# A change to a kernel

A Trainium2 kernel in Tile. Each change is traced through the code before it is run; then its result is given, and at the end why.

## The inputs

From the reference program:

~~~python
D_MODEL = 1024
BATCH = 1
SEQ = 512
DEPTH = 1
CHUNK = 64
LEFT_CHUNKS = 8
BAND = (LEFT_CHUNKS + 1) * CHUNK
N_HEADS = 8
HEAD_DIM = 64
ATTN_W = N_HEADS * HEAD_DIM
CONV_W = D_MODEL // 2
CONV_K = 3
MAX_REL_PAST = 256
NUM_REL = (CHUNK - 1) + MAX_REL_PAST + 1
PLE_DIM = 256
N_GROUPS = 4
EXPERTS_PER_GROUP = 8
N_EXPERTS = N_GROUPS * EXPERTS_PER_GROUP
TOP_K = 2
D_EXPERT = 512
BLK = 128
EPS = 1e-6
IN_WIDTHS = [ATTN_W, ATTN_W, ATTN_W, CONV_W, CONV_W, CONV_W, D_MODEL, D_MODEL]
IN_TOTAL = sum(IN_WIDTHS)
SPLITS = [int(v) for v in np.cumsum(IN_WIDTHS)[:-1]]
DEPTH_2 = 2
N_META = 16
N_A_LAYERS = DEPTH_2 // 2
N_B_LAYERS = DEPTH_2 - N_A_LAYERS
POOL_WINDOWS = (2, 4, 8, 16)
N_POOL_GROUPS = len(POOL_WINDOWS)
POOL_GROUP_DIM = D_MODEL // N_POOL_GROUPS
N_Q_HEADS = D_MODEL // HEAD_DIM
N_KV_HEADS = max(1, N_Q_HEADS // 8)
GROUP = N_Q_HEADS // N_KV_HEADS
ATTN_DIM = N_Q_HEADS * HEAD_DIM
KV_DIM = N_KV_HEADS * HEAD_DIM
WINDOW = 128
BLOCK = 128
N_BUCKETS = 32
def setup_inputs(seed=0):
    out = dict(first_inputs(seed))
    for name, value in second_inputs(seed + 1).items():
        if name != "x":
            out[name + "_2"] = value
    return out
def setup_inputs(seed=0):
    import zlib
    import numpy as np
    out = dict(_drawn_inputs(seed))
    spreads = {}
    factors = {'g_q': 6.283,
     'g_k': 4.637,
     'b_group': 41.143,
     'b_router': 3.684,
     'g_ple': 30.944,
     'b_ple_gate': 32.838,
     'b_k_2': 51.991,
     'b_q_2': 5.808,
     'sinks_2': 8.0}
    for name, (base, spread) in spreads.items():
        noise = np.random.default_rng([zlib.crc32(name.encode()), seed]).standard_normal(out[name].shape)
        drawn = base * np.exp(spread * noise) if base else spread * noise
        out[name] = __import__('jax').numpy.asarray(drawn.astype(out[name].dtype))
    for name, factor in factors.items():
        out[name] = (out[name] * factor).astype(out[name].dtype)
    return out
~~~

## The kernel

This version passes the check below. Parts that the changes do not touch are left out, as marked.

~~~python
import math
from collections import deque
from contextlib import ExitStack
import numpy as np
import concourse.bass as bass
import concourse.tile as tile
from concourse import mybir
from concourse.masks import make_identity
F32 = mybir.dt.float32
F32R = mybir.dt.float32r
F16 = mybir.dt.float16
BF16 = mybir.dt.bfloat16
I32 = mybir.dt.int32
AF = mybir.ActivationFunctionType
OP = mybir.AluOpType
AX = mybir.AxisListType
P = 128
D = 1024
# ... lines 19 to 41 left out
        self.net, self.nc, self.ats = net, net.nc, ats
# ... lines 43 to 61 left out
class Block:
    def __init__(self, net, pool, rows, j, si, y2):
        self.net, self.nc, self.pool = net, net.nc, pool
        self.rows, self.j, self.si, self.y2 = rows, j, si, y2
# ... lines 66 to 85 left out
    def down(self, f0, w, n=2):
        if f0 == 0:
            self.py = self.net.acc()
        for fc in range(f0, f0 + n):
            for hf in range(2):
                self.nc.tensor.matmul(self.py[SL * hf:SL * hf + SL], self.hT[:, fc],
                                      w(fc - f0, slice(512 * hf, 512 * hf + 512)), start=fc == 0, stop=fc == 3)
# ... lines 93 to 100 left out
class Net:
    def __init__(self, ctx, tc, a):
# ... lines 103 to 109 left out
        self.wp = pool("wp", 1)
# ... lines 111 to 115 left out
        self.ident = c.tile([P, P], F32, name="ident")
        make_identity(nc, self.ident)
# ... lines 118 to 122 left out
    def rows(self):
        x = []
        for _ in range(2):
# ... lines 126 to 132 left out
    def tmp(self, name="tmp"):
        self.n_ += 1
        return self.ps.tile([P, 512], F32, tag="tmp", bufs=2, name=f"{name}{self.n_}")
    def col(self, src, name):
# ... lines 137 to 143 left out
        raw = self.wp.tile([P, U], F32, tag="raw", bufs=2, name=f"raw{self.n_}")
        raw = raw[:, :ra * rb]
# ... lines 146 to 151 left out
    def pair(self, tag="wide"):
        return [self.slab8(tag).bitcast(F32R).rearrange("p (a b) -> p a b", a=4) for _ in range(2)]
    def conv(self, w, i):
        raw, (ra, rb), step, parts = w
# ... lines 156 to 161 left out
    def weight(self, src, shape):
        return self.cut(self.load(src, shape))
    def cut(self, w):
        for i in range(len(w[3])):
            self.conv(w, i)
        return self.parts(w)
    def parts(self, w):
        return lambda r, cs=slice(None): [x[:, r % w[2], cs] for x in w[3][r // w[2]]]
# ... lines 170 to 172 left out
    def high(self, hi, x):
        self.nc.scalar.activation(hi, x, AF.Copy)
# ... lines 175 to 181 left out
    def rstd(self, ss, rows, n, eps=True, out=None):
        r = self.small.tile([P, 8], F32, tag="rstd", bufs=8, name="rstd")[:rows, :n] if out is None else out
        if eps:
            self.nc.gpsimd.tensor_tensor(r, ss, self.eps[:rows, :n], OP.add)
            ss = r
        self.nc.gpsimd.tensor_tensor(r, ss, self.mhalf[:rows, :n], OP.pow)
        return r
    def rstd_row(self, x, rows, junk):
        ss = self.small.tile([P, 1], F32, tag="ss", name="ss")
        self.nc.scalar.activation(junk[:rows], x, AF.Square, scale=1.0 / 32.0, accum_out=ss[:rows])
        return self.rstd(ss[:rows], rows, 1)
    def gain(self, pool, src, rows=P, tag="gain", bufs=2):
        self.n_ += 1
        g = pool.tile([P, D], F32, tag=tag, bufs=bufs, name=f"gain{self.n_}")
        self.nc.sync.dma_start(g[:rows], bcast(src, rows))
        return g
    def to_feature(self, x, rows, to, col):
        nc = self.nc
        for q in range(2):
            ps = self.tmp()
            v = ps.rearrange("p (a b) -> p a b", a=4)
            for j in range(4):
                kc = 4 * q + j
                nc.tensor.transpose(v[:, j, :rows], x[:rows, kc * P:(kc + 1) * P], self.ident[:rows, :rows])
            self.split(*[y[:, :, col:col + rows] for y in to[q]], v[:, :, :rows])
    def mixer(self):
        nc, tc, a = self.nc, self.tc, self.a
        nT2 = [self.pair() for _ in range(2)]
        nT = lambda kc, cs=slice(None): [x[:, kc % 4, cs] for x in nT2[kc // 4]]
# ... lines 211 to 213 left out
        with tc.tile_pool(name="mx_e", bufs=2, reuse_waits="tile") as pe:
            row, ones = pe.tile([1, D], F32, name="row", bufs=1), pe.tile([1, P], F32, name="ones", bufs=1)
            nc.sync.dma_start(row, a["g_mix"].rearrange("(o d) -> o d", o=1))
            nc.vector.memset(ones, 1.0)
            gm = [self.acc() for _ in range(2)]
            for t in range(NT):
                nc.sync.dma_start(self.h[t], a["x"][t * P:(t + 1) * P, :])
                if t == 0:
                    first = self.load(w_in[:, 0:4, 0:512], (4, 512))
                    for hf in range(2):
                        nc.tensor.matmul(gm[hf], ones, row[:, 512 * hf:512 * hf + 512], start=True, stop=True)
# ... lines 225 to 228 left out
                for hf in range(2):
                    cs = slice(512 * hf, 512 * hf + 512)
                    nc.vector.scalar_tensor_tensor(xn[:, cs], self.h[t][:, cs], r, gm[hf], op0=OP.mult, op1=OP.mult)
                self.to_feature(xn, P, nT2, t * P)
        at = ExitStack()
        pa = at.enter_context(tc.tile_pool(name="mx_a", bufs=2, reuse_waits="tile"))
        bb = pa.tile([P, 3, 512], F32, name="bb", bufs=1)
        nc.sync.dma_start(bb, bcast(a["b_in"][0:1536].rearrange("(a b) -> a b", a=3), P))
        gq = pa.tile([P, 2], F32, name="gq", bufs=1)
        for j, nm in enumerate(("g_q", "g_k")):
            for s in range(2):
                nc.sync.dma_start(gq[64 * s:64 * s + 64, j:j + 1], a[nm].rearrange("(a b) -> a b", b=1))
        gqs = pa.tile([P, 2], F32, name="gqs", bufs=1)
        nc.vector.tensor_scalar(gqs[:, 0:1], gq[:, 0:1], 0.125, None, op0=OP.mult)
        nc.vector.tensor_copy(gqs[:, 1:2], gq[:, 1:2])
# ... lines 244 to 252 left out
        def tok_group(c0, halves=None, first=None):
            ps = [self.acc() for _ in range(NT)]
            for u in range(2):
                w = first if first and u == 0 else self.load(w_in[:, 4 * u:4 * u + 4, c0:c0 + 512], (4, 512))
                w = self.cut(w)
                n = 4 if first and u == 0 else 2
                for j0 in range(0, 4, n):
                    for t in range(NT):
                        for j in range(j0, j0 + n):
                            kc = 4 * u + j
                            self.mm3(ps[t], nT(kc, slice(t * P, (t + 1) * P)), w(j), kc == 0, kc == KC - 1)
                if u == 0 and halves:
                    for f in halves:
                        f()
            return ps
        def qk(j, dst, ps):
            x4 = pa.tile([P, NT, S], F32, tag="PT", name="x4", bufs=2)
            out = []
            for t in range(NT):
# ... lines 272 to 274 left out
                nc.scalar.activation(sq, x, AF.Square, scale=0.125)
                ss = self.small.tile([P, 8], F32, tag="ss8", name="ss8")
                nc.vector.tensor_reduce(ss, sq.rearrange("p (h d) -> p h d", h=8), AX.X, OP.add)
                r = self.rstd(ss, P, 8)
                x3 = x.rearrange("p (h d) -> p h d", h=8)
                nc.vector.tensor_tensor(x3, x3, r[:, :, None].to_broadcast([P, 8, 64]), OP.mult)
                def turn(t=t, x=x):
                    pst = self.tmp()
                    for c in range(4):
                        nc.tensor.transpose(pst[:, c * P:(c + 1) * P], x[:, c * P:(c + 1) * P], self.ident)
                    nc.scalar.activation(dst[:, :, t * P:(t + 1) * P], pst.rearrange("p (c q) -> p c q", c=4),
                                         AF.Copy, scale=gqs[:, j:j + 1])
                out.append(turn)
            return out
        qs = qk(0, qT, tok_group(0, first=first))
        nc.sync.dma_start(bin_f, a["b_in"].rearrange("(c p) -> p c", p=P))
        ks = qk(1, kT, tok_group(512, qs))
        bias0 = self.biases(pa, 0)
        vs = tok_group(1024, ks)
        later = deque()
        conv = self.short_conv(pa, w_in, nT, cw, bin_f, yc, later)
        next(conv)
        for t, ps in enumerate(vs):
# ... lines 298 to 304 stand in the diff
        at.close()
        self.pr = self.front.enter_context(tc.tile_pool(name="moe", bufs=1, reuse_waits="tile"))
        self.n2 = [self.pr.tile([P, D], F32, name=f"n2_{t}") for t in range(NT)]
        self.rt = self.front.enter_context(tc.tile_pool(name="rt", bufs=1, reuse_waits="tile"))
        self.mx = ExitStack()
        pm = self.mx.enter_context(tc.tile_pool(name="mx_m", bufs=1, reuse_waits="tile"))
        mT = self.mT = [pm.tile([P, KC, S], F32R, name=f"mT{i}") for i in range(2)]
        w_pa = a["w_pa"].rearrange("(kc p) n -> p kc n", p=P)
        w_pc = a["w_pc"].rearrange("(kc p) n -> p kc n", p=P)
        for g in range(4):
# ... lines 315 to 320 left out
            for nm, c0, bc in (("a", 3072, 24), ("c", 4096, 32)):
                w = self.weight(w_in[:, :, c0 + 256 * g:c0 + 256 * (g + 1)], (8, 256))
                for m in range(2):
                    ps = self.acc()
                    for kc in range(KC):
                        self.mm3(ps, w(kc, slice(m * P, (m + 1) * P)), nT(kc),
# ... lines 327 to 331 left out
            for nm, wsrc, src in (("a", w_pa, ya), ("c", w_pc, yc)):
                w = self.weight(wsrc[:, :, 256 * g:256 * (g + 1)], (4, 256))
                for m in range(2):
                    ps = self.acc()
                    for kc in range(4):
                        self.mm3(ps, w(kc, slice(m * P, (m + 1) * P)), [x[:, kc] for x in src],
# ... lines 338 to 342 left out
    def short_conv(self, pa, w_in, nT, cw, bin_f, yc, later):
# ... lines 344 to 360 left out
        def end(g, m, ps):
            k = 2 * g + m
            y = st["cg"][:, m]
            nc.vector.scalar_tensor_tensor(y, ps, bin_f[:, 16 + k:17 + k], y, op0=OP.add, op1=OP.mult)
            self.split(yc[0][:, k], yc[1][:, k], y)
        groups = [(c0 + 256 * g, f, g) for g in range(2) for c0, f in ((2560, gate), (1536, taps), (2048, end))]
        load = lambda i: self.load(w_in[:, :, groups[i][0]:groups[i][0] + 256], (8, 256))
        raw = [load(0), load(1)]
        self.cut(raw[0])
        def cut(i, m):
            self.conv(raw[i], m)
            if m and i + 1 < len(groups):
                raw.append(load(i + 1))
        yield
        for i, (_, f, g) in enumerate(groups):
            w = self.parts(raw[i])
            for m in range(2):
                ps = self.acc()
                for kc in range(KC):
                    self.mm3(ps, w(kc, slice(m * P, (m + 1) * P)), nT(kc), kc == 0, kc == KC - 1)
                    if i + 1 < len(groups) and kc == 0:
                        later.append(lambda i=i, m=m: cut(i + 1, m))
# ... lines 383 to 385 left out
    def biases(self, pa, c):
        out = [pa.tile([P, 512], F32, tag="bias", name="bias", bufs=4) for _ in range(2)]
# ... lines 388 to 390 left out
    def heads_and_conv(self, pa, conv, later, bias0, qT, kT, vt, ya):
        nc = self.nc
        V = nc.vector
        units = [(c, t) for c in range(4) for t in reversed(range(NT))]
        bias, PT, held = {0: bias0}, {}, {}
# ... lines 396 to 398 left out
        def scores(c, t):
            n = P * (t + 1)
            ps = [self.acc() for _ in range(2)]
            for j in range(2):
                rows = slice(64 * j, 64 * j + 64)
                nc.tensor.matmul(ps[j][:, :n], qT[rows, c, t * P:(t + 1) * P], kT[rows, c, :n], start=True, stop=True)
            mx = self.small.tile([P, 8], F32, tag="mx", name="mx")
            s = [pa.tile([P, 512], F32, tag="s", name="s", bufs=4) for _ in range(2)]
# ... lines 407 to 413 left out
            held[c, t] = s, mx
        def norm(c, t):
            n = P * (t + 1)
            s, mx = held[c, t]
# ... lines 418 to 420 left out
        def turn(c, t):
            n = P * (t + 1)
            s, _ = held.pop((c, t))
            if t == NT - 1:
                PT[c] = [pa.tile([P, NT, S], F32, tag="PT", name="PT", bufs=2) for _ in range(2)]
            for j in range(2):
                ps = self.tmp()
                for kb in range(t + 1):
                    nc.tensor.transpose(ps[:, kb * P:(kb + 1) * P], s[j][:, kb * P:(kb + 1) * P], self.ident)
# ... lines 430 to 438 left out
        def steps(n):
            for _ in range(n):
                next(conv, None)
        def flush():
            if later:
                later.popleft()()
        for i, (c, t) in enumerate(units + [(4, NT - 1)]):
# ... lines 446 to 448 left out
            if c < 4:
# ... lines 450 to 452 left out
                scores(c, t)
# ... lines 454 to 463 left out
        while later:
            later.popleft()()
        assert next(conv, None) is None
    def head(self):
# ... lines 468 to 471 left out
        ps = [self.acc() for _ in range(NT)]
# ... lines 473 to 507 left out
    def logit_rows(self, t):
        nT = self.nT[:, t % 2]
        for q in range(2):
            ps = self.tmp()
# ... lines 512 to 569 left out
        before = pe.tile([P, P], BF16, name="before", bufs=1)
        nc.vector.tensor_scalar(before, iof, 0.0, None, op0=OP.is_gt)
        ones = pe.tile([P, P], BF16, name="ones", bufs=1)
        nc.vector.memset(ones, 1.0)
        slot = self.slot = pr.tile([P, SL], F32, name="slot", bufs=1)
        nc.gpsimd.iota(slot, pattern=[[1, SL]], base=1, channel_multiplier=0, allow_small_or_imprecise_dtypes=True)
# ... lines 576 to 584 left out
        self.ones, self.before, self.rank = ones, before, rank
    def route(self):
        nc, pe, pr, lg, rank = self.nc, self.rt, self.pr, self.lg, self.rank
        ones, before, slot, tokv = self.ones, self.before, self.slot, self.tokv
        V, G = nc.vector, nc.gpsimd
# ... lines 590 to 645 left out
        at = self.at = pr.tile([P, NT, N_E], F32, name="at", bufs=1)
# ... lines 647 to 680 left out
        V.scalar_tensor_tensor(dd, e2, 1.0, den, op0=OP.add, op1=OP.mult)
# ... lines 682 to 695 left out
        V = self.nc.vector
# ... lines 697 to 699 left out
        V.tensor_scalar(f, x, 0.0, 8192.0, op0=OP.is_equal, op1=OP.mult)
        V.tensor_scalar(f, f, self.half, None, op0=OP.add)
        V.scalar_tensor_tensor(si, x, 2.0, f, op0=OP.mult, op1=OP.add)
    def place(self, at):
        self.n_ += 1
        nm = f"ew{self.n_}"
        if at in ("wide", "wide2"):
            return [self.slab8(at)]
        if at == "cut":
            return [self.wp.tile([P, U // 2], F32, tag=tag, bufs=4, name=f"{nm}{tag}") for tag in ("whi", "wlo")]
        pool, tag, n = {"y": (self.keep, "y", 4 * L2), "h": (self.keep, "h", 2 * D), "raw": (self.wp, "raw", U)}[at]
        return [pool.tile([P, n], F32, tag=tag, bufs=2, name=nm)[:, :U]]
    def moe(self):
# ... lines 713 to 730 left out
        held, free = deque(), {}
# ... lines 732 to 871 left out
        V = nc.vector
# ... lines 873 to 937 left out
            self.tail.pool = es.enter_context(self.tc.tile_pool(name="rest", bufs=1, reuse_waits="tile"))
# ... lines 939 to 941 left out
class Clock:
    LAG, GRAIN = 0.14, 16
    def __init__(self):
        self.at, self.floor, self.cur = {}, 0.0, 0.0
        self.tiles, self.rings = {}, {}
    def reset(self):
        self.at, self.floor, self.cur = {}, 0.0, 0.0
# ... lines 949 to 953 left out
    def add(self, t, bufs=None):
# ... lines 955 to 963 left out
        self.tiles[t.name] = np.full((2, n // self.GRAIN + 1), free)
    def part(self, x):
# ... lines 966 to 969 left out
        row = dims[0][0] or 1
# ... lines 971 to 973 left out
        at = np.array([x.offset % row if row > 1 else 0])
# ... lines 975 to 995 left out
        self.at[eng] = end = t + dur
# ... lines 997 to 1030 left out
class Engine:
    def __init__(self, real, name, clock):
        self.real, self.name, self.clock, self.ident = real, name, clock, None
# ... lines 1034 to 1042 left out
    def warm(self, a):
        c, ident = self.clock, self.ident
        wait = c.start("tensor", a[1:], []) - c.start("tensor", [], a[:1])
        if wait > IDLE:
            out = a[0][:, :P]
            for _ in range(int(WARM * wait / 0.107)):
# ... lines 1049 to 1052 left out
        self.real, self.bufs, self.clock = real, bufs, clock
    def tile(self, *a, bufs=None, **k):
        bufs = bufs or self.bufs
# ... lines 1056 to 1066 left out
    def __init__(self, t, rows, at=0):
# ... lines 1068 to 1071 left out
        p, k, cs = at
# ... lines 1073 to 1083 left out
class Stream:
    RING, RAW = 4, 2
    def __init__(self, net, nc, clock):
        self.net, self.nc, self.pool, self.clock = net, nc, net.wp, clock
        self.units, self.order = [], []
        self.raw, self.left, self.live, self.ready = {}, {}, {}, {}
        self.todo = deque()
        self.n_load = self.n_conv = self.n_take = self.n_free = self.low = 0
    def unit(self, src, ra, rb, by="row", fix=None):
        n = -(-ra * rb // (U // 2))
        cut = []
# ... lines 1095 to 1121 left out
        for _ in range(n):
# ... lines 1123 to 1127 left out
    def fill(self):
        c = self.clock
        while self.todo:
            eng, key, _ = self.todo[0]
# ... lines 1132 to 1137 left out
        raw = self.pool.tile([P, U], F32, tag="raw", bufs=self.RAW, name=f"raw{u}")
        self.raw[u] = raw[:, :ra * rb].rearrange("p (a b) -> p a b", a=ra)
        self.nc.sync.dma_start(self.raw[u], src)
        self.ready["raw", u] = self.clock.cur
    def conv(self, j):
        u, (rs, cs) = self.order[j]
        high, low = self.units[u][3] or (self.net.high, self.net.low)
        at = [rs.start] if self.units[u][3] else None
        a, b = rs.stop - rs.start, cs.stop - cs.start
        t = []
        def cut(k0, k1):
            return [x[:, k0:k1] for x in t] + [self.raw[u][:, rs.start + k0:rs.start + k1, cs]] + (
                [rs.start + k0] if at else [])
# ... lines 1151 to 1157 left out
        def lo(k0, k1):
            low(*cut(k0, k1))
# ... lines 1160 to 1170 left out
    def take(self, n):
        out = []
        for _ in range(n):
            while self.n_take not in self.live:
# ... lines 1175 to 1178 left out
    def free(self, parts):
        for p in parts:
            assert self.live.pop(self.n_free) is p
            self.n_free += 1
        self.pump()
class Rest:
    def __init__(self, net, out):
        self.net, self.tc, self.a, self.out = net, net.tc, net.a, out
        self.clock = Clock()
        self.nc = Timed(net.nc, self.clock)
        self.V = self.nc.vector
        self.n_ = 0
        self.sides, self.blocked = [], {}
        self.done = {}
        self.rings, self.n_acc, self.held = {}, 0, None
# ... lines 1194 to 1196 left out
        self.halves = [slice(0, 256), slice(256, L2)]
# ... lines 1198 to 1207 left out
    def mark(self, key):
        self.done[key] = self.clock.cur
# ... lines 1210 to 1212 left out
    def step_side(self):
        e = min(self.sides)
        self.sides.remove(e)
# ... lines 1216 to 1220 left out
        else:
            e[0] = self.clock.cur
            if isinstance(r, tuple) and r not in self.done:
                self.blocked.setdefault(r, []).append(e)
            else:
                e[0] = max(e[0], self.done[r]) if isinstance(r, tuple) else e[0] + (r or 0.0)
                self.sides.append(e)
        self.clock.cur = was
    def turn(self):
        if self.st.low:
            self.st.fill()
        while self.sides and min(self.sides)[0] <= self.clock.now and (
                self.held is None or self.n_acc - self.held <= 4):
# ... lines 1234 to 1238 left out
    def main(self, *gens):
        for g in gens:
            self.clock.cur = self.clock.now
            for _ in g:
                self.turn()
    def until(self, *what):
        while not all(k in self.done for k in what):
            self.clock.floor = max(self.clock.now, min(self.sides)[0])
            self.turn()
        self.clock.floor = max([self.clock.floor] + [self.done[k] for k in what])
# ... lines 1249 to 1252 left out
    def claim(self, tag, bufs):
        ring = self.rings.setdefault(tag, deque())
        if len(ring) == bufs:
            while not ring[0]:
                self.step_side()
            ring.popleft()
        ring.append([])
        return ring[-1]
    def room(self, tag, bufs, n=1):
        ring = self.rings.setdefault(tag, deque())
        while not all(list(ring)[:max(0, len(ring) + n - bufs)]):
            yield 0.3
    def acc(self):
        place = self.claim("acc", 6)
        self.n_acc += 1
        return self.net.acc(), place.append
    def tmp(self):
        place = self.claim("tmp", 2)
        return self.net.tmp(), place.append
    def main_acc(self):
        if self.held is None:
            self.held = self.n_acc
        ps, place = self.acc()
        place(True)
# ... lines 1277 to 1279 left out
    def tile(self, tag, bufs, shape, dt=F32):
        self.n_ += 1
        return self.pool.tile(shape, dt, tag=tag, bufs=bufs, name=f"{tag}_{self.n_}")
    def big(self):
        return self.tile("big", 2, [P, D])
    def row(self):
        return self.tile("row", 2, [P, 512])
    def act(self):
        return [self.tile(f"act{i}", 2, [P, 4 * L2], F32R) for i in range(2)]
    def act4(self, halves=False):
        if halves:
# ... lines 1291 to 1297 left out
    def gain(self, src):
        g, was = self.tile("gain", 3, [P, D]), self.clock.cur
        self.nc.sync.dma_start(g, bcast(src, P))
        self.clock.cur = was
        return g
    def square(self, x, rows):
        s = self.net.small.tile([P, 1], F32, tag="sq", bufs=12, name="sq")
        junk = self.tile("junk", 1, [P, D], BF16)
        self.nc.scalar.activation(junk[:rows, :x.shape[1]], x, AF.Square, scale=1.0 / 32.0, accum_out=s[:rows])
        return s
    def post_add(self, parts, rows, hs, g, ends=()):
        V = self.V
        sums = [self.square(x, rows) if s is None else s for _, x, s in parts]
# ... lines 1311 to 1313 left out
        r = self.net.rstd(s[:rows], rows, 1, eps=False)
        yield
        for cs, x, _ in parts:
            V.scalar_tensor_tensor(x, x, r, g[:rows, cs], op0=OP.mult, op1=OP.mult)
            V.tensor_tensor(hs[:rows, cs], x, hs[:rows, cs], OP.add)
# ... lines 1319 to 1324 left out
    def out_rows(self, t, y, s0, s1, g):
        rows, h = slice(t * P, (t + 1) * P), self.net.h[t]
        yield
        self.V.scalar_tensor_tensor(s0, s0, EPS, s1, op0=OP.add, op1=OP.add)
        r = self.net.rstd(s0, P, 1, eps=False)
        self.V.tensor_tensor(y[:, 512:], y[:, 512:], g[:, 512:], OP.mult)
        yield
        for hf in range(2):
            cs = slice(512 * hf, 512 * hf + 512)
# ... lines 1334 to 1336 left out
    def pre(self, tile, g):
        hs, rows, col = tile
        s = self.square(hs[:rows], rows)
        yield
        r = self.net.rstd(s[:rows], rows, 1)
        yield
        yield from self.room("dg", 2)
        place = self.claim("dg", 2)
        dg = self.tile("dg", 2, [P, P])
        self.V.tensor_scalar(dg[:rows, :rows], self.net.ident[:rows, :rows], r, None, op0=OP.mult)
        yield
        for q in range(2):
            yield from self.room("tmp", 2)
            v, end = self.tmp()
            v = v.rearrange("p (a b) -> p a b", a=4)
            for j in range(4):
                kc = 4 * q + j
                self.nc.tensor.matmul(v[:, j, :rows], hs[:rows, kc * P:(kc + 1) * P], dg[:rows, :rows],
                                      start=True, stop=True)
            yield
            x = [y[:, 4 * q:4 * q + 4, col:col + rows] for y in self.x]
            if g is None:
                yield from self.cut(*x, v[:, :, :rows])
            else:
                c = [g[:, 4 * q + j:4 * q + j + 1] for j in range(4)]
                for j in range(4):
                    self.nc.scalar.activation(x[0][:, j], v[:, j, :rows], AF.Copy, scale=c[j])
                yield
                for j in range(4):
                    self.V.scalar_tensor_tensor(x[1][:, j], v[:, j, :rows], c[j], x[0][:, j].bitcast(F32),
                                                op0=OP.mult, op1=OP.subtract)
# ... lines 1368 to 1373 stand in the diff
        self.net.low(hi, lo, x)
    def chain(self, ps, steps):
        n = len(steps)
        for i, (l, r) in enumerate(steps):
            self.mm3(ps, l, r, i == 0, i == n - 1)
            yield
    def plan_rows(self, w, fix=None):
        src = w.rearrange("(kc p) n -> p kc n", p=P)
        for hf in range(2):
# ... lines 1383 to 1385 left out
    def combine(self, y2):
# ... lines 1387 to 1395 left out
        for t in range(NT):
# ... lines 1397 to 1399 left out
            for q in range(2):
                if q and t:
                    yield ("n", t - 1)
                cs = slice(512 * q, 512 * q + 512)
# ... lines 1404 to 1410 left out
    def features(self, t):
        h = self.net.h[t]
        s = self.square(h, P)
        for q in range(2):
            yield from self.room("tmp", 2)
            v, end = self.tmp()
            v = v.rearrange("p (a b) -> p a b", a=4)
            for j in range(4):
                self.nc.tensor.transpose(v[:, j], h[:, (4 * q + j) * P:(4 * q + j + 1) * P], self.net.ident)
            yield
            yield from self.cut(*[x[:, 4 * q:4 * q + 4, t * P:(t + 1) * P] for x in self.x], v)
            end(True)
        self.nc.tensor.ident = self.net.ident
        self.net.rstd(s, P, 1, out=self.rg[:, t:t + 1])
        self.mark(("n", t))
        yield
    def gate(self, then):
        for hf in range(2):
            self.until(("n", 0))
            w = []
            for ts in ((0,), (1,), (2, 3)) if hf == 0 else ((0,), (1,), (2,), (3,)):
                self.until(*[("n", t) for t in ts])
                self.held = self.n_acc
                banks = [self.acc() for _ in ts]
                for kc in range(KC):
                    if len(w) <= kc // 2:
                        w += self.st.take(1)
                    for t, (ps, _) in zip(ts, banks):
# ... lines 1439 to 1443 left out
                self.held = None
                for t, (ps, end) in zip(ts, banks):
                    self.side(self.gate_out(t, hf, ps, end))
                    if hf:
                        then(t)
    def gate_out(self, t, hf, ps, end):
        cs = slice(512 * hf, 512 * hf + 512)
# ... lines 1451 to 1459 left out
        end(True)
        self.mark(("h", t, hf))
    def pool_weights(self):
        a = self.a
        g = self.gpool
        sc = self.gain(a["pool_scale"])
        raw = [self.big().rearrange("p (a b) -> p a b", a=4) for u in range(2)]
# ... lines 1467 to 1471 left out
        for u, x in enumerate(raw):
            for k in range(4):
# ... lines 1474 to 1477 left out
                if k % 2:
                    yield
                    yield from self.cut(*[y[:, c - 1:c + 1] for y in w], x[:, k - 1:k + 1])
# ... lines 1481 to 1483 left out
    def bands(self):
        own, other = [self.tile("kt", 2, [P, L2]) for _ in range(2)]
        self.nc.sync.dma_start(own[:, :4 * P], self.a["bands"][:, :4 * P])
        self.nc.sync.dma_start(other[:, :192], self.a["bands"][:, 4 * P:])
        cut = lambda x, c, n, rows=P: x[:rows, c:c + 4 * n].rearrange("p (a b) -> p a b", a=4)
        self.own, self.tail = cut(own, 0, P), cut(other, 0, 16)
        self.mt, self.mo = cut(other, 64, 16, 16), cut(other, 128, 16, 16)
    def pool_tile(self, tile, prev, before, gains):
        nc, V = self.nc, self.V
        hs, rows, col = tile
# ... lines 1494 to 1496 left out
        else:
            yield ("h", col // P, 1)
            yield ("begun",)
        if before is not None:
            yield ("b", before)
        s = self.square(hs[:rows], rows)
        yield
        r = self.net.rstd(s[:rows], rows, 1)
        yield
        n = rows + 16 if col != S - P else rows
        slab = self.slab()
        own = slab[:rows, :4 * n].rearrange("p (a b) -> p a b", a=4)
        over = self.state[col] = slab[:, 640:768].rearrange("p (a b) -> p a b", a=KC)
# ... lines 1510 to 1513 left out
        if prev is not None:
            yield ("b" if prev == S else "c", prev)
        if meta:
            place = self.claim("row", 2)
            x = self.tile("row", 2, [P, 512], F32R)
# ... lines 1519 to 1522 left out
        for k0, k1 in ((0, 3), (3, 6), (6, 8)):
            yield from self.room("acc", 6)
            ps, end = self.acc()
            v = ps[:, :(k1 - k0) * n].rearrange("p (a b) -> p a b", a=k1 - k0)
            for k in range(k0, k1):
                nc.tensor.matmul(v[:, k - k0], hs[:rows, k * P:(k + 1) * P], own[:, k // 2], start=True, stop=True)
            yield
            if prev is not None:
# ... lines 1531 to 1538 left out
            end(True)
        yield
        self.mark(("b", col))
# ... lines 1542 to 1545 left out
        for q in range(2):
            yield from self.room("acc", 6)
            ps, end = self.acc()
            ends.append(end)
# ... lines 1550 to 1554 left out
            parts.append((slice(512 * q, 512 * q + 512), ps[:rows], None))
        self.mark(("c", col))
        if meta:
            place.append(True)
        yield
        yield from self.post_add(parts, rows, hs, gains[0], ends=ends)
        yield from self.pre(tile, gains[1])
        self.mark(("f0", col))
    def plan_up(self, lay, f):
        wgu = self.a["w_gate_up"][lay].rearrange("(kc p) n -> p kc n", p=P)
        self.st.add(self.st.unit(wgu[:, :, f * P:(f + 2) * P], KC, 256, "col"),
                    self.st.unit(wgu[:, :, D_FF + f * P:D_FF + (f + 2) * P], KC, 256, "col"))
    def up(self, f0, f1, cols, act):
        for f in range(f0, f1):
            if f not in act:
                new = self.act4(halves=not self.wide)
# ... lines 1571 to 1574 left out
            for cs in cols:
                n = cs.stop - cs.start
                self.held = self.n_acc
                pss = []
                for w in (wg, wu):
                    pss.append(self.acc())
                    yield from self.chain(pss[-1][0][:, :n], [([x[:, kc] for x in w], [x[:, kc, cs] for x in self.x])
                                                              for kc in range(KC)])
                if cs is cols[-1]:
                    self.st.free(ws)
                self.held = None
# ... lines 1586 to 1588 left out
    def up_out(self, pss, A, cs, n, key):
        (g, g_end), (u, u_end) = pss
        yield from self.room("row", 2)
        place = self.claim("row", 2)
        sl = self.row()[:, :n]
# ... lines 1594 to 1599 left out
        yield from self.cut(*[x[:, cs] for x in A], sl)
        place.append(True)
        self.mark(key)
    def reach(self, act, f, cs):
        keys = [k for c, k in act["keys", f] if c.start < cs.stop and cs.start < c.stop and k not in self.done]
        if keys:
            self.until(*keys)
    def plan_down(self, lay, f0, f1):
        wdn = self.a["w_down"][lay].rearrange("(fc p) n -> p fc n", p=P)
        for dq in range(4):
            self.st.add(self.st.unit(wdn[:, f0:f1, 256 * dq:256 * dq + 256], f1 - f0, 256, "col"))
    def down(self, f0, f1, cols, act, yT, first):
        for c in range(KC):
            w, = self.st.take(1)
            for cs in cols:
# ... lines 1615 to 1619 left out
                if cs is cols[-1]:
# ... lines 1621 to 1626 left out
                self.held = None
# ... lines 1628 to 1633 left out
    def down_tokens(self, f0, f1, act, yt, first, last):
        for hf in range(2):
            cs = slice(512 * hf, 512 * hf + 512)
            nh = (f1 - f0) // 2
            by_tile = last is not None and hf == 1
            ps = {} if by_tile else {t: self.main_acc() for t in range(NT)}
            def step(t, i, w):
                for k in range(2):
                    f = f0 + 2 * i + k
                    ts = slice(t * P, (t + 1) * P)
# ... lines 1644 to 1646 left out
            def end(t):
                y = yt[t // 2][:, :2 * D].rearrange("p (a b) -> p a b", a=2)[:, t % 2]
                if first:
                    self.nc.scalar.copy(y[:, cs], ps[t])
                else:
                    self.V.tensor_tensor(y[:, cs], ps[t], y[:, cs], OP.add)
                if by_tile or t == NT - 1:
                    self.held = None
                if last is not None:
                    last(t, y, hf)
            if by_tile:
                ws = self.st.take(nh)
                for t in range(NT):
# ... lines 1660 to 1663 left out
                    end(t)
                self.st.free(ws)
            else:
                for i in range(nh):
                    w, = self.st.take(1)
                    for t in range(NT):
                        step(t, i, w)
                        yield
                        if i == nh - 1:
                            end(t)
                    self.st.free([w])
    def to_window(self, tile, yT, g):
        hs, rows, col = tile
        parts, ends = [], []
        for q in range(2):
            yield from self.room("acc", 6)
            ps, end = self.acc()
            ends.append(end)
            y = yT[q].rearrange("p (a b) -> p a b", a=4)
            for j in range(4):
                self.nc.tensor.transpose(ps[:rows, j * P:(j + 1) * P], y[:, j, col:col + rows], self.net.ident)
# ... lines 1685 to 1691 stand in the diff
            gain = lambda k: getattr(self, name)[:, r0 + k:r0 + k + 1]
            def high(hi, x, k0):
                for k in range(x.shape[1]):
                    self.nc.scalar.activation(hi[:, k], x[:, k], AF.Copy, scale=gain(k0 + k))
            def low(hi, lo, x, k0):
                for k in range(x.shape[1]):
                    self.V.scalar_tensor_tensor(lo[:, k], x[:, k], gain(k0 + k), hi[:, k].bitcast(F32),
                                                op0=OP.mult, op1=OP.subtract)
            return high, low
# ... lines 1701 to 1704 left out
    def plan_q(self):
        wq = self.a["w_q"].rearrange("(kc p) n -> p kc n", p=P)
        for u in range(4):
            self.st.add(self.st.unit(wq[:, :, 256 * u:256 * u + 256], KC, 256, fix=self.scaled("gq")(0)))
    def window_consts(self):
        nc, a = self.nc, self.a
        self.kT = [self.tile("kt", 2, [P, L2]) for _ in range(2)]
# ... lines 1712 to 1726 left out
    def kv(self, cs, tiles):
        n = cs.stop - cs.start
        place = self.claim("row", 2)
        vT = self.row()[:, :n]
        for nm in range(2):
            w, = self.st.take(1)
            ps = self.main_acc()[:, :n]
            yield from self.chain(ps, [([x[:, kc] for x in w], [x[:, kc, cs] for x in self.x]) for kc in range(KC)])
            self.st.free([w])
            self.held = None
            if nm:
                self.nc.scalar.activation(vT, ps, AF.Identity, bias=self.bkv[:, 1:2])
            else:
                for g in range(2):
                    gs = slice(64 * g, 64 * g + 64)
# ... lines 1742 to 1747 left out
        for t, col, rows in tiles:
            ps, end = self.tmp()
            end(True)
            col -= cs.start
            self.nc.tensor.transpose(ps[:rows, :P], vT[:, col:col + rows], self.net.ident)
# ... lines 1753 to 1755 left out
        place.append(True)
    def q(self, half):
        cs = slice(256 * half, 256 * half + 256)
        q = self.qT[half] = self.ybuf()[:, :2048].rearrange("p (a b) -> p a b", a=KC)
        for u in range(4):
            w = self.st.take(2)
            for m in range(2):
                ps = self.main_acc()[:, :256]
                c = 2 * u + m
                yield from self.chain(ps, [([x[:, kc % 4, m * P:(m + 1) * P] for x in w[kc // 4]],
# ... lines 1766 to 1768 left out
                self.V.tensor_scalar(q[:, c], ps, self.bq[:, c:c + 1], 0.125, op0=OP.add, op1=OP.mult)
                self.held = None
            self.mark(("q", half, u))
    def heads(self, t, hq):
        nc, V = self.nc, self.V
# ... lines 1774 to 1781 left out
        while not self.scores:
            yield 0.3
        s = self.scores.popleft()
        st = self.net.small.tile([P, 4, 2, 2], F32, tag="st", name="st", bufs=3)
        yield from self.room("acc", 6, 2)
        banks = [self.acc() for _ in range(2)]
        pv = [ps.rearrange("p (a b) -> p a b", a=2)[:, :, :n] for ps, _ in banks]
        q, c0 = self.qT[t // 2], P * (t % 2)
        e = N_META + (t + 1) * P
        for i in range(2):
            for d in range(2):
                b = slice(64 * d, 64 * d + 64)
# ... lines 1794 to 1817 left out
        PT = []
        yield from self.room("pt", 2, 2)
        turns = [self.claim("pt", 2).append for _ in range(2)]
        for turn, (a, b) in zip(turns, ((0, k0), (k0, n))):
            x = self.tile("pt", 2, [P, 512])
            yield from self.room("tmp", 2)
            ps, end = self.tmp()
            for d in range(2):
                for i in range(2):
                    c = (2 * d + i) * P
                    nc.tensor.transpose(ps[:b - a, c:c + P], s[d][:, i, a:b], self.net.ident)
            yield
            nc.scalar.copy(x[:b - a], ps[:b - a])
            end(True)
            PT.append((x[:b - a], turn))
        self.scores.append(s)
        self.next_heads()
        yield
        yield from self.room("acc", 6)
        ps, end = self.acc()
        gs = slice(64 * g, 64 * g + 64)
        v = [(self.vt[NT] if t == 0 else self.vt[t - 1])[:k0, gs], self.vt[t][:, gs]]
        for j in range(2):
            for d in range(2):
                nc.tensor.matmul(ps[64 * d:64 * d + 64, :256], v[j], PT[j][0][:, 256 * d:256 * d + 256],
                                 start=j == 0, stop=j == 1)
            PT[j][1](True)
        yield
        c = 2 * (hq % 2)
        o = [x[:, c:c + 2, t * P:(t + 1) * P] for x in self.oT[hq // 2]]
        yield from self.cut(*o, ps[:, :256].rearrange("p (a b) -> p a b", a=2))
        end(True)
        self.mark(("a", t, hq))
    def next_heads(self):
        if self.quads:
            self.side(self.heads(*self.quads.popleft()))
    def o_proj(self, ts, bo, then):
        ss, mix = {}, None
        for hf in range(2):
            cs = slice(512 * hf, 512 * hf + 512)
            w = self.st.take(4)
            for t in ts:
                self.until(*[("a", t, i) for i in range(4)])
                if mix is None:
# ... lines 1862 to 1872 left out
                self.held = None
                ss[t, hf] = self.square(m[:, cs], P)
# ... lines 1875 to 1893 left out
    def run(self, y2, proj):
        nc, a, net, st = self.nc, self.a, self.net, self.st
# ... lines 1896 to 1899 left out
        for nm, bufs in (("ps", 1), ("small", 4), ("keep", 1), ("wp", 1)):
# ... lines 1901 to 1907 left out
        xt = [(h[t], P, t * P) for t in range(NT)]
        mt = (meta, N_META, S)
        H, Q, F = self.halves, [slice(0, 256), slice(256, S)], [slice(0, S)]
        self.state, self.proj = {}, proj
        g = []
        def begin():
            yield ("pool",)
            self.means = [self.tile("big", 2, [P, D], F32R) for _ in range(2)]
            g.extend([self.gain(a["norm_mix_post"][0]), self.gf0])
            self.mark(("begun",))
        def then(t):
            self.side(self.pool_tile(xt[t], [S, 0, P, 2 * P][t], [None, S, 0, P][t], g))
# ... lines 1920 to 1923 left out
        self.bg = self.gain(a["b_ple_gate"])
# ... lines 1925 to 1934 left out
        gpost = self.gain(a["norm_ffn_post"][0])
        self.side(self.window_consts())
        self.main(self.up(0, 4, H[1:], act), self.up(4, 8, H, act))
        yT = [self.ybuf() for _ in range(2)]
# ... lines 1939 to 1943 left out
        self.qT = {}
        for i, x in enumerate([mt] + xt[2:]):
            self.side(self.to_window(x, yT, gpost), 1.5 + 3.0 * i)
        self.main(self.down(16, 22, H[:1], act, yT, False))
        for t in range(2):
            self.side(self.to_window(xt[t], yT, gpost), 1.2 + 2.5 * t)
        self.until(*[("w", x[2]) for x in xt[2:] + [mt]])
        wpost, bo = self.gain(a["norm_mix_post"][1]), self.gain(a["b_o"])
        self.oT = [self.act4() for _ in range(2)]
        halves = lambda xs: [x.rearrange("p (k b) -> p k b", k=2) for x in xs]
        self.scores = deque(halves([x[:, 512 * d:512 * d + 512] for d in range(2)])
                            for x in (self.big(), self.big()))
        self.quads = deque((t, hq) for t in (3, 2, 0, 1) for hq in range(4))
        rows = [(t, P * t, P) for t in range(NT)] + [(NT, S, N_META)]
        vt = self.tile("meta", 1, [P, D])
        self.vt = [vt[:, P * t:P * t + P] for t in range(NT + 1)]
        self.main(self.kv(H[1], rows[2:]))
        for _ in range(2):
            self.next_heads()
        self.main(self.q(1))
        self.until(("w", 0), ("w", P))
        self.main(self.kv(H[0], rows[:2]))
        self.scores.append(halves([self.row(), self.row()]))
# ... lines 1967 to 1976 stand in the diff
        act = {}
        self.main(self.up(0, 4, Q[1:], act))
        self.until(("f1", 0), ("f1", 1))
        gpost = self.gain(a["norm_ffn_post"][1])
        self.main(self.up(0, 4, Q[:1], act), self.up(4, 8, F, act))
        yt = [self.ybuf() for _ in range(2)]
        self.main(self.down_tokens(0, 8, act, yt, True, None))
        act = {}
        self.main(self.up(8, 16, F, act), self.down_tokens(8, 16, act, yt, False, None))
        act = {}
        ss = {}
        def last(t, y, hf):
            cs = slice(512 * hf, 512 * hf + 512)
            ss[t, hf] = self.square(y[:, cs], P)
            self.side(self.out_rows(t, y, ss[t, 0], ss[t, 1], gpost) if hf else self.times(y[:, cs], gpost[:, cs]))
        self.main(self.up(16, 22, F, act), self.down_tokens(16, 22, act, yt, False, last))
        while self.sides:
# ... lines 1994 to 2042 left out
        net = Net(ctx, tc, a)
        net.mixer()
        net.head()
        net.tail = Rest(net, out)
        net.tail.gp = net.const.tile([P, KC], F32, name="gplec")
        tc.nc.sync.dma_start(net.tail.gp, a["g_ple"].rearrange("(c p) -> p c", p=P), allow_slow_non_contiguous=True)
        net.rest(*net.moe())
def kernel(**inputs):
    import concourse.bacc as _bacc
    from concourse.bass_utils import run_bass_kernel_spmd as _run
# ... lines 2053 to 2061 left out
~~~

## The check

Each version is built for the chip and then run in the instruction-level simulator with its race detector on. The run must end, and the outputs must be finite and agree with the reference within bounds. A version can fail by a data race, a semaphore race, a deadlock, NaN or inf, wrong values, a read of memory that it has not written, or a refusal by the build. The simulator fills memory that was never written with NaN and refuses most reads of bytes that still belong to an earlier tile. Tile gives a tile its slot at its first write; tiles of one tag take their slots in the order in which the code first writes them, while other ready work may be reordered; a deadlock over slots is found when the kernel is built. The race detector takes semaphore waits and drains, with what follows from them, as order. Queue order serves between TensorE's matmuls and transposes, except in the row-tile case below; on another engine it does not order a compute instruction's write after an earlier compute instruction's read, whatever the distance. It also counts as data races, when nothing orders them, two engines on one PSUM bank and 32-partition quadrant, reads included; two matmuls from different row tiles of one tiling mode into one bank and quadrant; and two Pool instructions in which different Q7 cores both read or both write the same 16 partitions, the cores being counted from each operand's start partition. A wait on an engine's compute instruction covers its earlier compute instructions. Most reads of SBUF or PSUM bytes last written under another tensor's name are refused, padding included.

## Change 1, to the kernel above

~~~diff
--- before.py
+++ after.py
@@ -298,7 +298,7 @@
             nc.vector.tensor_tensor(vt[:, t], ps, bb[:, 2], OP.add)
         self.cols = {nm: self.col(src, nm) for nm, src in (
             ("gpool", a["norm_mix_pre"][0]), ("gf0", a["norm_ffn_pre"][0]), ("gkv", a["kv_norm"]),
-            ("gq", a["norm_mix_pre"][1]), ("gf1", a["norm_ffn_pre"][1]), ("bq", a["b_q"]))}
+            ("gq", a["norm_mix_pre"][1]), ("bq", a["b_q"]))}
         self.const.tile([P, 16], F32, name="even")
         with tc.manual_schedule():
             self.heads_and_conv(pa, conv, later, bias0, qT, kT, vt, ya)
@@ -1368,6 +1368,48 @@
             end(True)
             if q:
                 place.append(True)
+    def pre_rows(self, tile, place, g=None):
+        hs, rows, col = tile
+        s = self.square(hs[:rows], rows)
+        yield
+        r = self.net.rstd(s[:rows], rows, 1)
+        yield
+        def scale(q):
+            cs = slice(512 * q, 512 * q + 512)
+            x, end = yield from place()
+            if g is None:
+                self.nc.scalar.activation(x[:rows], hs[:rows, cs], AF.Copy, scale=r)
+            else:
+                self.V.scalar_tensor_tensor(x[:rows], hs[:rows, cs], r, g[:rows, cs], op0=OP.mult, op1=OP.mult)
+            return x, end
+        x, done = yield from scale(0)
+        yield
+        for q in range(2):
+            yield from self.room("tmp", 2)
+            v, end = self.tmp()
+            v = v.rearrange("p (a b) -> p a b", a=4)
+            for j in range(4):
+                self.nc.tensor.transpose(v[:, j, :rows], x[:rows, j * P:(j + 1) * P], self.net.ident[:rows, :rows])
+            done(True)
+            if q == 0:
+                x, done = yield from scale(1)
+            yield
+            yield from self.cut(*[y[:, 4 * q:4 * q + 4, col:col + rows] for y in self.x], v[:, :, :rows])
+            end(True)
+    def half_row(self):
+        yield from self.room("row", 2)
+        end = self.claim("row", 2).append
+        return self.row(), end
+    def half_scores(self):
+        held = []
+        def place():
+            if not held:
+                while not self.scores:
+                    yield 0.3
+                held.append(self.scores.popleft())
+                return held[0][0].rearrange("p a b -> p (a b)"), lambda _: None
+            return held[0][1].rearrange("p a b -> p (a b)"), lambda _: self.scores.append(held[0])
+        return place
     def cut(self, hi, lo, x):
         self.net.high(hi, x)
         yield
@@ -1685,7 +1727,7 @@
             parts.append((slice(512 * q, 512 * q + 512), ps[:rows], None))
         yield
         yield from self.post_add(parts, rows, hs, g, ends=ends)
-        yield from self.pre(tile, None)
+        yield from self.pre_rows(tile, self.half_row)
         self.mark(("w", col))
     def scaled(self, name):
         def at(r0):
@@ -1967,10 +2009,11 @@
         self.next_heads()
         self.main(self.q(0))
         self.x, self.wide = [x[:, :KC * S].rearrange("p (a b) -> p a b", a=KC) for x in xs], True
+        gf1 = self.gain(a["norm_ffn_pre"][1])
         def after(t, m, s0, s1):
             yield from self.post_add([(slice(0, 512), m[:, :512], s0), (slice(512, D), m[:, 512:], s1)], P,
                                      h[t], wpost)
-            yield from self.pre(xt[t], self.gf1)
+            yield from self.pre_rows(xt[t], self.half_scores(), gf1)
             self.mark(("f1", t))
         self.main(self.o_proj((3, 2), bo, after), self.o_proj((0, 1), bo, after))
         self.until(("f1", 2), ("f1", 3))
~~~

### Trace

1. The diff, hunk by hunk.
- Hunk 1 drops `"gf1"` from `self.cols`, so one column tile and its load go away.
- Hunk 2 adds `pre_rows`, `half_row` and `half_scores`. They touch tags "sq", "junk", "rstd", "row" (2 slots of [128, 512]), PSUM "tmp" (2 banks), the `self.scores` views and `self.x`.
- Hunk 3 makes `to_window` call `pre_rows(tile, self.half_row)` with `g=None`.
- Hunk 4 adds `gf1 = self.gain(...)`, tag "gain" with 3 slots, and `after` calls `pre_rows` with `half_scores()`.

2. Is `self.gf1` still read? The printed reader `self.pre(xt[t], self.gf1)` is replaced, and the new `gf1` is a local of `run`. Where `cols` becomes attributes is left out. `gf0` and `gq` stay in the dictionary.

3. Values of `pre_rows`. The old code formed `hs.T @ diag(r)` and then scaled feature chunk kc by the gain column. The new code, for q=0, writes `x[:rows] = hs[:rows, 0:512] * r * g[:rows, 0:512]`. The transposes j=0..3 put features 128j.. into `v[:, j, :rows]`, and `cut` sends them to chunks 0..3. For q=1, columns 512:1024 go to chunks 4..7. `gain` lays the 1024 values along the free axis on every partition, so `g[:rows, cs]` matches `hs[:rows, cs]`. For the meta tile rows=16: `x[:16]` is written, `x[:16, ...]` is read with `ident[:16, :16]`, and `v[:, :, :16]` is both written and read. The product is the same up to rounding.

4. Operand legality. `activation(..., AF.Copy, scale=r)` takes an fp32 [rows,1] SBUF pointer; the Trainium skill, "ScalarE: Activation LUTs", allows scale as a per-partition pointer operand. The `scalar_tensor_tensor` has `hs`, `r` and `g` in SBUF, all from partition 0, so no quadrant mismatch arises. The transposes are fp32 from SBUF into one PSUM bank of 512 columns. Each bank's writes and the two readers in `cut` are one tile's accesses, which Tile orders.

5. Does "row" deadlock in `to_window`? Three sides start (mt, xt[2], xt[3]). In `half_row`, `room` and `claim` have no yield between them, and the write follows at once in `scale`. Side A holds row n, waits for `room("tmp", 2)`, emits four transposes, calls `done(True)`, and then asks for row n+1 while holding a "tmp" bank.
With A and B each holding one row, A releases n, and ring[0] is marked if A's row is older. If B's row is older, A waits on B, and B needs a "tmp" bank. The ring is first in, first out, so B needs the older "tmp" entry ended. That entry can belong to C only if C sits in its `cut`, or waits in `scale(1)` after releasing its row.
Suppose C holds tmp m and waits for a row, A holds tmp m+1 and waits, and B holds the oldest row without a bank. The row ring is then [B's, A's]. C released its row before taking the wait, and C's entry must have been popped by a later claim. The sequence would be ring [X, C] with X unmarked, C waiting, X done, then A claiming, then B claiming, both ahead of C. That gives [A, B], where A is older, and A's release lets A or C go on.
The order [B, A] needs A to pass B: A yields once after `scale(0)` and takes tmp m+1 before B does. Then C and A wait for B's row and B waits for tmp m. This needs four claims crowding within C's 0.3 polling step. The starts are staggered by `1.5 + 3.0 * i` and `1.2 + 2.5 * t`, and the step costs come from `Clock` lines that are left out. The cycle is conceivable but the printed lines do not force it.

6. Later "row" users. `kv(H[1])` calls `claim("row", 2)`, which steps sides until ring[0] is marked, and it holds `vT` until `place.append(True)`. Sides for xt[0] and xt[1] may still run, and they poll in `room` behind that entry. `kv` takes "tmp" with `end(True)` at once, and its `claim` steps the sides. A side in `scale(1)` holding tmp m could wait on `vT`'s entry while `kv` waits for tmp m. With ring [A row, vT], A's release marks ring[0], so A claims and the ring becomes [vT, A']. A then finishes and ends its bank. B at `scale(0)` waits holding no bank, which blocks nothing. With ring [vT, A'] where A' is A's first half, A would wait on `vT` while holding a bank. `kv` claims two banks in turn for three tiles, so the second claim would need A's entry. This needs A to claim its first row after `kv` has claimed `vT`'s and before `kv` ends. Those sides start at 1.2 and 3.7, and `until` first covers three windows; the timing is not printed.
The two unclaimed `self.row()` tiles for the third score come after `until(("w", 0), ("w", P))` and `kv(H[0])`, so every `half_row` tile has been released by then.

7. `half_scores`. The first call pops a score pair and returns half 0 with a no-op end. The second call returns half 1, and its end appends the pair back after the q=1 transposes are emitted. `halves` split 512 columns as (k b) and the rearrange merges them back into a contiguous [128, 512]. All 128 rows and 512 columns are written before the transposes read them, under the same tile. `heads` returns its pair with `self.scores.append(s)` without waiting for another pair, though it can wait for a "tmp" bank that `after` holds. `place` waits for a pair while holding no bank, and its second call does not wait. Writes after the earlier transposes' reads are accesses to one tile that Tile orders.

8. Slots of "gain", 3 in number. The sequence is bg, pool_scale, norm_mix_post[0], gpost, wpost, bo, the new gf1, then the second gpost. At gf1's DMA the live tiles are wpost and bo. The first gpost was last read in `post_add` of `to_window`, all emitted before `("w", 0), ("w", P)` were marked, so a slot is free. The second gpost is written after `until(("f1", 2), ("f1", 3))` and `until(("f1", 0), ("f1", 1))`, so the readers of wpost, bo and gf1 come earlier in the code and do not depend on it. The ring closes and no SBUF is added.

9. `self.x` is rebound before `after` runs and after all `to_window` sides have ended, so each `cut` sees the intended buffer.

10. Weighing. No fault is certain. The open items are the hold-and-wait between "row" and "tmp" in steps 5 and 6, which depends on unprinted clock costs and would show as a hang. The riskiest new access on printed lines is gf1's write into the third "gain" slot, closed by `self.until(("w", 0), ("w", P))`. The forecast is a pass, with deadlock as the next most likely result.

Verdict before the run: it passes the check (chance of passing: 72 in 100).

### Result

The version deadlocked.

~~~text
DeadlockException: Deadlock detected!
Tile row_341_13391 (needed by I-13392, InstActivation from kernel.py::1039) is waiting for a slot of tag 'row' of pool 'rest' (bufs=2); all of that tag's slots are held by row_282_12079, row_283_12080.
Tile raw70_13520 (needed by I-13521, InstDMACopy from kernel.py::1039) is waiting for a slot of tag 'raw' of pool 'wp' (bufs=2); all of that tag's slots are held by raw68_13332, raw69_13380.
If the tiles on a line above must be live at the same time, raise bufs= for their tag or give some of them another tag.
  line 2101, in kernel: with tile.TileContext(nc) as tc:
~~~

## Trying a fix

The message says that `row_341`, first written by an activation, needs a "row" slot while `row_282` and `row_283` hold both. No step found this. The holders are likely the two unclaimed tiles of `self.scores.append(halves([self.row(), self.row()]))`, and `row_341` likely `sl` of `up_out`. Before the change only `heads` used that pair, and `o_proj` waits for all heads. Now `half_scores` pops any pair, so `after` for tile 0 or 1 can take the row pair. The code waits only for `("f1", 2), ("f1", 3)` before `self.up(0, 4, Q[1:], act)`; the ring of `claim` does not know these tiles, so `up_out` writes a new row ahead of their last uses. The `raw70` line likely follows from the stalled queues. One repair is to keep `after` off the row pair; the "big" pairs have no later claimant printed.

~~~diff
--- before.py
+++ after.py
@@ -1405,7 +1405,11 @@
         def place():
             if not held:
-                while not self.scores:
+                while True:
+                    free = [i for i, s in enumerate(self.scores) if s is not self.row_scores]
+                    if free:
+                        break
                     yield 0.3
-                held.append(self.scores.popleft())
+                held.append(self.scores[free[0]])
+                del self.scores[free[0]]
                 return held[0][0].rearrange("p a b -> p (a b)"), lambda _: None
             return held[0][1].rearrange("p a b -> p (a b)"), lambda _: self.scores.append(held[0])
@@ -2006,5 +2010,6 @@
         self.until(("w", 0), ("w", P))
         self.main(self.kv(H[0], rows[:2]))
-        self.scores.append(halves([self.row(), self.row()]))
+        self.row_scores = halves([self.row(), self.row()])
+        self.scores.append(self.row_scores)
         self.next_heads()
         self.main(self.q(0))
~~~

Only `heads` can now use the row pair, and every head is emitted before the first `up_out`, so both row slots come free without later code. The identity test needs `heads` to append the same list it popped, which its printed lines suggest. `after` may poll longer for one of two pairs, but heads return theirs and are finite in number. The open risks are a left-out rebinding, a later "big" user, and the row and tmp cycle of steps 5 and 6. Chance of passing: 84 in 100.

The patched version passed the check.

The pass bears out that keeping `after` off the row pair removes this deadlock and that no second fault shows in this check; it was not run on a chip. The patch cures the fault. It gives up one of three pairs for `pre_rows`, so `after` may wait for `heads` to return a "big" pair. That `heads` appends the list it popped, and what `raw70` waits on, were guesses at left-out lines. The unclaimed `self.row()` tiles still stay outside the ring, and any later user of them would need the same care.

## Why change 1 failed

The rule is the message's own: a tile waits while all `bufs` slots of its tag are held. A holder frees its slot only after its last use, so that use must not depend on the waiting tile. The message does not say which instruction held the last use of `row_282` and `row_283` behind `row_341`.

Before the change the last readers of the third pair were in `heads`, and `o_proj` passes `self.until(*[("a", t, i) ...])` for every tile before the first `up`. That order, not a `claim`, protected the slots.

On a chip. The build stops while the instructions are being ordered, so no program exists and nothing reaches a chip.

The trace in hindsight. Step 6 saw "The two unclaimed `self.row()` tiles" but checked only the row users before them. Step 7 then treated every pair alike and, as to deadlock, asked only whether `heads` and `after` could starve each other. No step visited `up_out`, so step 10's list of open items, which holds only the "row" and "tmp" waits, left out the fault.

Two printed places show the risk: `up_out` takes `self.row()` guarded only by the ring, and `self.until(("f1", 0), ("f1", 1))` stands after the first `up`.

Step 5's "four claims" is not shown: after C begins to wait, its sequence has the row claims of A and B and A's claim of a "tmp" bank. The "row"/"tmp" cycles of steps 5 and 6 are not the reported fault: the patched version keeps those lines and passed, and other timings were not run. Step 10 named the "gain" slot as the riskiest access, and the message does not list that tag.

To carry over. When a change gives a pooled scratch buffer a new, later user, find the tag behind each buffer in the pool. Check that the next tile that needs its slot is emitted after the new last use, or is held back by an entry in the kernel's own slot ring, or that the new last use does not wait on that tile in any way.
